# A change to a kernel

A Trainium2 kernel in raw Bass. Each change is traced through the code before it is run; then its result is given, and at the end why.

## The inputs

From the reference program:

~~~python
D_MODEL = 1024
BATCH = 1
SEQ = 256
DEPTH = 2
CHUNK = 64
Q_BLOCK = 128
PLE_DIM = 256
MLA_HEADS = 4
MLA_NOPE = 64
MLA_ROPE = 32
MLA_V = 64
MLA_Q_RANK = 192
MLA_KV_RANK = 128
ROPE_THETA = 10000.0
DIFF_HEADS = 4
DIFF_QK = 64
DIFF_V = 2 * DIFF_QK
SB_HEADS = 4
SB_D = 64
REL_BUCKETS = 32
REL_MAX_DIST = 128
N_EXPERTS = 16
N_GROUPS = 4
EXPERTS_PER_GROUP = N_EXPERTS // N_GROUPS
TOP_K = 2
D_EXPERT = 512
MLA_IN = MLA_Q_RANK + MLA_KV_RANK + MLA_ROPE
DIFF_IN = 2 * DIFF_HEADS * 2 * DIFF_QK + DIFF_HEADS * DIFF_V
SB_IN = 3 * SB_HEADS * SB_D
D_IN = MLA_IN + DIFF_IN + SB_IN
D_MIX = MLA_HEADS * MLA_V + DIFF_HEADS * DIFF_V + SB_HEADS * SB_D
DEEPNORM_ALPHA = (2 * DEPTH) ** 0.25
DEEPNORM_BETA = (8 * DEPTH) ** -0.25
EPS = 1e-5
NEG_INF = -1e30
GLA_HEADS = 4
GLA_DK = 128
GLA_DV = 128
GLA_QK = GLA_HEADS * GLA_DK
GLA_V = GLA_HEADS * GLA_DV
GLA_GATE_RANK = 16
GLA_GATE_NORM = 16.0
GLA_CHUNK = 64
GMLP_GROUPS = 4
GMLP_GROUP_CH = 128
GMLP_CHUNK = 128
MOBA_HEADS = 4
def setup_inputs(seed=0):
    out = dict(first_inputs(seed))
    for name, value in second_inputs(seed + 1).items():
        if name != "x":
            out[name + "_2"] = value
    return out
def setup_inputs(seed=0):
    import zlib
    import numpy as np
    out = dict(_drawn_inputs(seed))
    spreads = {}
    factors = {'mla_q_norm': 8.0,
     'mla_kv_norm': 4.767,
     'w_gate_up_2': 2.763,
     'b_gate_2': 7.772,
     'gla_norm_w_2': 27.333,
     'gmlp_ln_g_2': 51.629,
     'gmlp_ln_b_2': 48.596,
     'gmlp_b_s_2': 2.992}
    for name, (base, spread) in spreads.items():
        noise = np.random.default_rng([zlib.crc32(name.encode()), seed]).standard_normal(out[name].shape)
        drawn = base * np.exp(spread * noise) if base else spread * noise
        out[name] = __import__('jax').numpy.asarray(drawn.astype(out[name].dtype))
    for name, factor in factors.items():
        out[name] = (out[name] * factor).astype(out[name].dtype)
    return out
~~~

## The kernel

This version passes the check below. Parts that the changes do not touch are left out, as marked.

~~~python
from contextlib import ExitStack
import numpy as np
import concourse.mybir as mybir
F32 = mybir.dt.float32
F32R = mybir.dt.float32r
I32 = mybir.dt.int32
ALU = mybir.AluOpType
ACT = mybir.ActivationFunctionType
AX = mybir.AxisListType
P = 128
SLOTS = P // 2
GROUP = 4
S = 256
NT = S // P
D = 1024
KD = D // P
# ... lines 17 to 78 left out
def weight_plan(a):
# ... lines 80 to 117 left out
    for l in range(DEPTH):
# ... lines 119 to 140 left out
        cols("ff1 0", a["w_ff1_2"][l], 0)
        for i in range(16):
            if i + 1 < 16:
                cols(f"ff1 {i + 1}", a["w_ff1_2"][l], 256 * (i + 1))
# ... lines 145 to 167 left out
    def mark(self, name, *label, by=1):
        self.count[name] = self.count.get(name, 0) + by
        if label:
            self.value[name, label] = self.count[name]
        return self.sem(name), by
# ... lines 173 to 176 left out
    def at(self, name, *label):
        return self.sem(name), self.value[name, label] if self.counted else 1
    def now(self, name):
        return self.sem(name), self.count.get(name, 0)
class Banks:
# ... lines 182 to 187 left out
        for sig, old in sorted({f for b in banks for f in self.former[b]}):
# ... lines 189 to 193 left out
    def take(self, pe, label, by, n=1, among=8):
        b = self.turn % among
        if b + n > among:
            b = 0
        self.turn = b + n
        return self.hold(pe, label, list(range(b, b + n)), by)
    def wait_free(self, pe, bank):
        for sig, label in sorted({f for f in self.former[bank] if f}):
            pe.wait_ge(*self.signals.at(sig, label))
    def of(self, label):
        return self.first.get(label, 0)
# ... lines 205 to 212 left out
def build(nc, a, out):
    with ExitStack() as ctx:
# ... lines 215 to 219 left out
        sig = Signals(lambda name: ctx.enter_context(nc.semaphore(name)))
        banks = Banks(sig)
# ... lines 222 to 231 left out
        hT = (sb("hT_hi", [P, KD, S], F32R), sb("hT_lo", [P, KD, S], F32R))
# ... lines 233 to 252 left out
        PS = ctx.enter_context(nc.psum_tensor("PS", [P, 8, 512], F32))
        ident = const[:, C_IDENT:C_IDENT + P]
        tri, ones = const[:, C_TRI:C_TRI + P], const[:, C_ONES:C_ONES + P]
        before = const[:, C_SBKEEP:C_SBKEEP + P]
# ... lines 257 to 268 left out
        def one_bank(b, n):
            return PS[:, b, :].rearrange("p (h s) -> p h s", h=n)
# ... lines 271 to 399 left out
        def transpose(pe, o, i):
            n = i.shape[0]
            return pe.transpose(o, i, const[0:n, C_IDENT:C_IDENT + n])
        def project_T(pe, names, x, by, KC=KD, among=8, between=None, norm=None):
            for name in names:
                u = use(pe, name)
                b = banks.take(pe, name, by, among=among)
                for j in range(u.n // P):
                    if j and between is not None:
                        take_steps(between, 2)
                    for k in range(KC):
                        if norm and j == 0 and k % 4 == 0:
                            pe.wait_ge(*sig.at("dve_took", f"{norm} T1{k // 4}"))
                        if u.u == j == 0 and k == 4:
                            pe.wait_ge(*sig.at("w_hi", u.u, 1))
                            pe.wait_ge(*sig.at("xT_dve", 1))
                            lo_ready(pe, u)
                        last = weights_still(pe, PS[:, b, j * S:(j + 1) * S], u, at_k(u.pair, k, j * P, (j + 1) * P),
                                             at_k(x, k, 0, S), k == 0, k == KC - 1, j == k == 0)
                last.then_inc(*sig.mark("ps", name))
        def project_T_wide(pe, names, x, by, KC=KD, among=8):
            for name in names:
                u = use(pe, name)
                for c in range(2):
                    b = banks.take(pe, f"{name} c{c}", by, among=among)
# ... lines 425 to 431 left out
        def project_rows(pe, label, names, n, x, by, among=8, at=None, between=None, norm=None):
            if norm:
                keep_clock(pe, banks.turn % among, 8)
                turn_tile(pe, norm, 0)
            b = [banks.hold(pe, f"{label} t{t}", (at[t],), by) if at else banks.take(pe, f"{label} t{t}", by, among=among)
                 for t in range(NT)]
            k0 = 0
            for name in names:
                if k0 and between is not None:
                    between()
                u = use(pe, name)
                if norm:
                    keep_clock(pe, banks.turn % among, 4)
                for t in range(NT):
                    if norm and t:
                        turn_tile(pe, norm, 1)
                    for k in range(u.k):
                        kk = k0 + k
                        if norm and kk % 4 == 0:
                            pe.wait_ge(*sig.at("dve_took", f"{norm} T{t}{kk // 4}"))
                        last = rows_still(pe, PS[:, b[t], 0:n], u, at_k(x, kk, t * P, (t + 1) * P), at_k(u.pair, k, 0, n),
                                          kk == 0, kk == KD - 1, t == k == 0)
                    if t == 0 and name == names[-1]:
                        last.then_inc(*sig.mark("ps", f"{label} t0"))
# ... lines 456 to 458 left out
        def accumulate_rows(pe, names, x, k_of, label, first, final, ready=(), turns=False, midway=None):
# ... lines 460 to 464 left out
            for group in groups:
                for t in range(NT):
# ... lines 467 to 469 left out
                    for i, name in enumerate(group):
# ... lines 471 to 485 left out
                        elif sp:
                            last.then_inc(*sig.mark("ps", f"{label} t0"))
# ... lines 488 to 490 left out
        def project_tiles(pe, names, x, by, among=8, norm=None):
            for name in names:
                u = use(pe, name)
                if norm:
                    turn_tile(pe, norm, 0)
                b = banks.take(pe, name, by, among=among)
                if norm:
                    keep_clock(pe, banks.turn % among, 4)
                for t in range(NT):
                    if norm and t:
                        turn_tile(pe, norm, 1)
                    for k in range(KD):
                        if norm and k % 4 == 0:
                            pe.wait_ge(*sig.at("dve_took", f"{norm} T{t}{k // 4}"))
                        last = rows_still(pe, PS[:, b, t * S:(t + 1) * S], u, at_k(x, k, t * P, (t + 1) * P),
                                          at_k(u.pair, k, 0, S), k == 0, k == KD - 1, t == k == 0)
                    if norm and t == 0:
                        last.then_inc(*sig.mark("ps", f"{name} t0"))
                last.then_inc(*sig.mark("ps", name))
# ... lines 510 to 517 left out
        def rows_to_T(pe, label, first=0):
            for t in range(NT):
                keep_clock(pe, banks.turn % 4, 8 if t else first)
                turn_tile(pe, label, t)
# ... lines 522 to 537 left out
        def scores(pe, label, t, kq, at=None):
            n, nb = seg(t)[1], 1 if t == 0 else 2
            b = banks.take(pe, label, "act_took", n=nb) if at is None else banks.hold(
# ... lines 541 to 563 left out
        def turned_hi(act, label, t):
            for half in range(2):
                name = f"{label} T{t}{half}"
                act.wait_ge(*sig.at("ps", name))
                hi_part(act, hT[0][turned_slices(t, half)], one_bank(banks.of(name), 4)).then_inc(*sig.mark("hT_hi", name))
        def turned_lo(dve, label, t):
            for half in range(2):
                name, sl = f"{label} T{t}{half}", turned_slices(t, half)
                dve.wait_ge(*sig.at("hT_hi", name))
                lo_part(dve, hT[1][sl], one_bank(banks.of(name), 4), hT[0][sl]).then_inc(*sig.mark("dve_took", name))
# ... lines 574 to 576 left out
        def norm_vector(dve, label, scale, turned=True):
            for t in range(NT):
# ... lines 579 to 586 left out
                elif turned:
# ... lines 588 to 600 left out
            if turned:
# ... lines 602 to 607 left out
        def norm_scalar(act, label, turned=True):
            for t in range(NT):
                norm_squares(act, label, t)
                if turned:
# ... lines 612 to 689 left out
        def tables_scalar(act):
# ... lines 691 to 695 left out
            for i in range(16):
# ... lines 697 to 705 left out
                yield
# ... lines 707 to 711 left out
            yield
# ... lines 713 to 716 left out
        def tables_vector(dve):
            c = "tab_dve"
            def angles(blk):
# ... lines 720 to 722 left out
                for part in range(2):
# ... lines 724 to 727 left out
                    yield
# ... lines 729 to 731 left out
                    yield
# ... lines 733 to 736 left out
                    yield
# ... lines 738 to 740 left out
            yield
# ... lines 742 to 747 left out
            yield
            dve.wait_ge(*sig.at("tab_pool", "positions"))
            first_angles = angles(0)
            for i in range(16):
# ... lines 752 to 759 left out
                yield
# ... lines 761 to 767 left out
            yield
# ... lines 769 to 772 left out
            yield
# ... lines 774 to 786 left out
        def tables_tensor(pe):
            pe.wait_ge(*sig.at("tab_dve", "bias steps"))
            for i in range(16):
                b = banks.take(pe, f"bias {i}", "act_took", n=2)
# ... lines 791 to 796 left out
                yield
# ... lines 798 to 834 left out
        def tensor_block1(pe, tables, l):
# ... lines 836 to 842 left out
            else:
                project_rows(pe, n_("mla 0"), L("mla 0"), 256, hT, "act_took", among=4, norm=f"ln2 {l - 1}")
            project_T(pe, L("diff q0"), hT, "act_took")
            project_T(pe, L("diff q1"), hT, "act_took")
            for name in ("diff k0", "diff k1"):
                take_steps(tables, 2)
                project_T(pe, L(name), hT, "act_took", between=tables)
            take_steps(tables, 2)
            if l == 0:
                project_rows(pe, n_("mla 0"), L("mla 0"), 256, hT, "act_took")
            take_steps(tables, 2)
            u = use(pe, n_("mla 1"))
            b = banks.take(pe, n_("mla 1 r"), "act_took")
            for k in range(KD):
                last = weights_still(pe, PS[0:96, b, 0:S], u, at_k(u.pair, k, 0, 96), at_k(hT, k, 0, S), k == 0,
# ... lines 858 to 864 left out
            b = banks.take(pe, n_("kr swap"), "dve_took")
            pe.matmul(PS[64:96, b, 0:S], swap32, kraw, start=True, stop=True).then_inc(*sig.mark("ps", n_("kr swap")))
            b = banks.take(pe, n_("mla 1 c"), "act_took")
# ... lines 868 to 872 left out
            project_T(pe, L("sb q"), hT, "act_took")
# ... lines 874 to 881 left out
            project_T(pe, L("sb k"), hT, "act_took")
            for t in range(NT):
                pe.wait_ge(*sig.at("mla_dve", n_(f"rows {t}")))
                b = banks.take(pe, n_(f"crow T{t}"), "act_took")
# ... lines 886 to 888 left out
            project_rows(pe, n_("sb v"), L("sb v"), 256, hT, "act_took", at=(3, 0))
# ... lines 890 to 917 left out
            project_rows(pe, n_("diff v"), L("diff v0", "diff v1"), 512, hT, "act_took", at=(6, 7))
            pe.wait_ge(*sig.at("act_took", n_("diff") + " turn0"))
            pe.wait_ge(*sig.at("dve_took", n_("diff") + " turn1"))
            for t in range(NT):
                pe.wait_ge(*sig.at("act_took", n_("diff v") + f" t{t}"))
                b = banks.hold(pe, n_(f"diff o{t}"), (2 + t,), "act_took")
                for hd in range(4):
                    o = one_bank(b, 4)[:, hd, :]
# ... lines 926 to 972 left out
            for half in range(2):
                for t in range(NT):
                    b = banks.take(pe, n_(f"ple proj {half}{t}"), "act_took", among=4)
# ... lines 976 to 982 left out
        def scalar_block1(act, feed, tables, l):
            L = lambda *names: tuple(f"{n} {l}" for n in names)
            n_ = lambda name: f"{name} {l}"
            copy = lambda o, i: act.activation(o, i, ACT.Copy)
            into = lambda dst: lambda view, c: copy(dst[:, c:c + 2, :], view)
            def first_rows():
                rows_takes(act, feed, n_("mla 0"), L("mla 0"), "act_took", lambda view, t: copy(crow[:, t, 0:256], view[:, 0:256]))
# ... lines 990 to 1006 left out
            copy(kraw, PS[64:96, banks.of(n_("mla 1 r")), 0:S])
            copy(latent_T, PS[0:64, banks.of(n_("mla 1 r")), 0:S]).then_inc(*sig.mark("act_took", n_("mla 1 r")))
            take_steps(tables, 2)
            act.wait_ge(*sig.at("ps", n_("mla 1 c")))
            copy(crow[:, :, 256:320], PS[:, banks.of(n_("mla 1 c")), 0:128].rearrange("p (t n) -> p t n", t=NT)).then_inc(
# ... lines 1012 to 1033 left out
            copy(sqkT[:, 2:4, :], PS[:, banks.of(n_("sb k")), :].rearrange("p (j s) -> p j s", j=2)).then_inc(
# ... lines 1035 to 1045 left out
            rows_takes(act, feed, n_("sb v"), L("sb v"), "act_took",
                       lambda view, t: copy(sv[:, t, :, :], view[:, 0:256].rearrange("p (h d) -> p h d", h=4)))
            act.wait_ge(*sig.at("ps", n_("mla v")))
            copy(mv.rearrange("p t h d -> p (t h d)"), PS[:, banks.of(n_("mla v")), :]).then_inc(
# ... lines 1050 to 1053 left out
            copy(k4[0:64, :, 0, :], kview[0:64, :, :])
            copy(k4[0:64, :, 1, :], kview[64:128, :, :]).then_inc(*sig.mark("act_took", n_("mla k")))
            act.wait_ge(*sig.at("ps", n_("mla qv")))
            copy(qf[0:64, :, :], two_banks(banks.of(n_("mla qv")))[0:64, :, :]).then_inc(*sig.mark("act_took", n_("mla qv")))
            turn_takes(act, n_("diff"), 6, 0, AT, copy).then_inc(*sig.mark("act_took", n_("diff") + " turn0"))
# ... lines 1059 to 1067 left out
            rows_takes(act, feed, n_("diff v"), L("diff v1"), "act_took",
                       lambda view, t: copy(dv[:, t, :, :], view.rearrange("p (h d) -> p h d", h=4)))
            act.activation(mem(9216, 1), col(COL_NHALF), ACT.Exp)
            for t in range(NT):
                act.wait_ge(*sig.at("ps", n_(f"diff o{t}")))
                copy(orow1[:, t, :, :], one_bank(banks.of(n_(f"diff o{t}")), 4)).then_inc(*sig.mark("act_took", n_(f"diff o{t}")))
# ... lines 1074 to 1083 left out
            for t in range(NT):
                act.wait_ge(*sig.at("ps", n_(f"diff y{t}")))
                step(act, "act_took", act.activation(y_raw[t], one_bank(banks.of(n_(f"diff y{t}")), 4), ACT.Copy,
# ... lines 1087 to 1090 left out
            hi_part(act, opa[0][:, 6:8, :], one_bank(banks.of(n_("sb y")), 2)).then_inc(*sig.mark("act_took", n_("sb y")))
# ... lines 1092 to 1095 left out
            turn_takes(act, n_("mla"), 0, 0, MT, copy).then_inc(*sig.mark("act_took", n_("mla") + " turn0"))
            feed(n_("w_o 3"))
            act.wait_ge(*sig.at("ps", n_("mla y")))
            hi_part(act, opa[0][:, 0:2, :], one_bank(banks.of(n_("mla y")), 2)).then_inc(*sig.mark("act_took", n_("mla y")))
            feed(n_("w_o 0"))
            norm_squares(act, n_("ln1"), 0)
            for half in range(2):
                for t in range(NT):
                    name = n_(f"ple proj {half}{t}")
                    act.wait_ge(*sig.at("ps", name))
                    copy(ple[:, t, 512 * half:512 * half + 512], PS[:, banks.of(name), :]).then_inc(*sig.mark("act_took", name))
# ... lines 1107 to 1111 left out
        def vector_block1(dve, feed, tables, l):
            L = lambda *names: tuple(f"{n} {l}" for n in names)
            n_ = lambda name: f"{name} {l}"
            copy = dve.tensor_copy
# ... lines 1116 to 1140 left out
            step(dve, "dve_took", dve.tensor_tensor(kr2, PS[64:96, banks.of(n_("kr swap")), 0:S], sin1[64:96, :], ALU.mult),
                 n_("kr swap"))
# ... lines 1143 to 1193 left out
            step(dve, "dve_took", dve.tensor_tensor(qr2, qv[96:128, :, :], bcast_mid(sin1[96:128, :], 4), ALU.mult), n_("mla qv"))
            dve.wait_ge(*sig.now(c))
            dve.tensor_tensor(qf[64:96, :, :], qr, qr2, ALU.add).then_inc(*sig.mark(c, n_("q rope")))
            turn_takes(dve, n_("diff"), 2, 1, AT, copy).then_inc(*sig.mark("dve_took", n_("diff") + " turn1"))
# ... lines 1198 to 1242 left out
            lo_part(dve, opa[1][:, 6:8, :], one_bank(banks.of(n_("sb y")), 2), opa[0][:, 6:8, :]).then_inc(
# ... lines 1244 to 1246 left out
            turn_takes(dve, n_("mla"), 2, 1, MT, copy).then_inc(*sig.mark("dve_took", n_("mla") + " turn1"))
# ... lines 1248 to 1251 left out
            lo_part(dve, opa[1][:, 0:2, :], one_bank(banks.of(n_("mla y")), 2), opa[0][:, 0:2, :]).then_inc(
# ... lines 1253 to 1294 left out
        def tensor_experts(pe, l):
            n_ = lambda name: f"{name} {l}"
            u = use(pe, n_("ple gate 0"))
            gate0 = banks.take(pe, n_("ple gate 0"), "act_took", among=4)
            def first_gate(t):
                for k in range(KD):
                    if k % 4 == 0:
                        pe.wait_ge(*sig.at("dve_took", n_("ln1") + f" T{t}{k // 4}"))
                    last = rows_still(pe, PS[:, gate0, t * S:(t + 1) * S], u, at_k(hT, k, t * P, (t + 1) * P),
# ... lines 1304 to 1309 left out
            b = banks.take(pe, n_("router"), "act_took", among=4)
            for t in range(NT):
                if t:
                    pe.wait_ge(*sig.at("dve_took", n_("ln1") + " T11"))
                for k in range(KD):
                    last = product_stacked(pe, PS[0:32, b, t * P:(t + 1) * P], rw_both[:, k, :],
                                           at_k(hT, k, t * P, (t + 1) * P), k == 0, k == KD - 1)
# ... lines 1317 to 1319 left out
            b = banks.take(pe, n_("router T"), "act_took", among=4)
# ... lines 1321 to 1324 left out
            project_tiles(pe, (n_("ple gate 1"), n_("ple gate 2")), hT, "act_took", among=4)
            pe.wait_ge(*sig.at("route_dve", n_("gate")))
            b = banks.take(pe, n_("counts"), "dve_took", among=4)
# ... lines 1328 to 1332 left out
            project_tiles(pe, (n_("ple gate 3"),), hT, "act_took", among=4)
            def turn_slots():
                b = banks.take(pe, n_("slot T"), "dve_took", among=4)
# ... lines 1336 to 1338 left out
            def spread(e_):
                b = banks.take(pe, n_(f"rows {e_}"), "dve_took", among=4)
# ... lines 1341 to 1344 left out
            def pick(group):
                pe.wait_ge(*sig.at("moe_dve", n_(f"columns {group}")))
                for kk in range(KD // 2):
                    b = banks.take(pe, n_(f"pick {group} {kk}"), "dve_took" if kk % 2 else "act_took", among=4)
# ... lines 1349 to 1355 left out
                b = banks.take(pe, n_(f"pick gate {group}"), "dve_took", among=4)
# ... lines 1357 to 1363 left out
            def gate_and_up(e_, i):
                if i == 0:
                    banks.take(pe, n_(f"gate up {e_}"), "act_took", among=4)
# ... lines 1367 to 1378 left out
            def turn_hidden(e_):
                b = banks.take(pe, n_(f"turn {e_}"), "dve_took", among=4)
# ... lines 1381 to 1384 left out
            def down(e_):
                b = banks.take(pe, n_(f"down {e_}"), "dve_took", among=4)
# ... lines 1387 to 1396 left out
            def add_to_tokens(e_):
                pe.wait_ge(*sig.at("dve_took", n_(f"rows {e_ - e_ % 2}")))
                for part in range(2):
                    pe.wait_ge(*(sig.at("dve_took", n_(f"down {e_}")) if part else sig.at("moe_act", n_(f"down {e_}"))))
                    for t in range(NT):
# ... lines 1402 to 1406 left out
                        if t == 0 and part == 1 and e_ == N_EXP - 1:
                            last.then_inc(*sig.mark("ps", n_("ln2") + " t0"))
# ... lines 1409 to 1435 left out
        def scalar_experts(act, feed, l):
# ... lines 1437 to 1469 left out
            def turn_hidden(e_):
# ... lines 1471 to 1474 left out
                act.activation(sil, one_bank(banks.of(name), 4)[:, :, 0:SLOTS], ACT.Silu).then_inc(
# ... lines 1476 to 1498 left out
        def route_vector(dve, l):
# ... lines 1500 to 1506 left out
            def first_max(vals, n, found):
                step(dve, c, dve.tensor_reduce(c2, vals, AX.X, ALU.max))
                step(dve, c, dve.tensor_tensor(found, vals, col1.to_broadcast([P, NT, n]), ALU.is_equal))
                yield
                step(dve, c, dve.tensor_tensor(found, found, bcast_mid(const[:, C_RANK + 16 - n:C_RANK + 16], NT), ALU.mult))
                step(dve, c, dve.tensor_reduce(c2, found, AX.X, ALU.max))
                yield
                step(dve, c, dve.tensor_tensor(found, found, col1.to_broadcast([P, NT, n]), ALU.is_equal))
                yield
            dve.wait_ge(*sig.at("act_took", n_("router T")))
            step(dve, c, dve.tensor_tensor(sel, sc, bcast_mid(rb_row[:, :], NT), ALU.add))
            yield
            for d0, w_, o_ in ((1, 3, 0), (2, 2, 3), (3, 1, 5)):
                step(dve, c, dve.tensor_tensor(p6[:, :, o_:o_ + w_], s4[:, :, 0:w_], s4[:, :, d0:d0 + w_], ALU.add))
                yield
            step(dve, c, dve.tensor_reduce(g8, p6, AX.X, ALU.max))
            yield
            yield from first_max(gs, 4, ig)
# ... lines 1525 to 1527 left out
            yield
            yield from first_max(sel, 16, pick1)
            step(dve, c, dve.tensor_scalar(slot, pick1, NEG, None, ALU.mult))
            step(dve, c, dve.tensor_tensor(sel, sel, slot, ALU.add))
            yield
            yield from first_max(sel, 16, pick2)
            step(dve, c, dve.tensor_tensor(pick1, pick1, pick2, ALU.add))
            step(dve, c, dve.tensor_tensor(gate, pick1, sc, ALU.mult))
            yield
# ... lines 1537 to 1539 left out
            yield
# ... lines 1541 to 1547 left out
            dve.tensor_reduce(most, PS[:, b, 32:48], AX.X, ALU.max).then_inc(*sig.mark("dve_took", n_("counts")))
# ... lines 1549 to 1552 left out
        def vector_experts(dve, feed, l):
# ... lines 1554 to 1582 left out
            def hot_rows(e_):
                dve.wait_ge(*sig.at("ps", n_(f"spread {e_}")))
                dve.tensor_scalar(from_slot, one_bank(banks.of(n_(f"rows {e_}")), 2), col(COL_PART), None,
# ... lines 1586 to 1590 left out
                    dve.tensor_copy(picked_to(group, kk), PS[:, banks.of(name), :]).then_inc(*sig.mark("dve_took", name))
                name = n_(f"pick gate {group}")
                dve.wait_ge(*sig.at("ps", name))
                dve.tensor_copy(gate_of(group), PS[:, banks.of(name), 0:GROUP]).then_inc(*sig.mark("dve_took", name))
                if group + 1 < N_EXP // GROUP:
                    hot_columns(group + 1)
            def turn_hidden(e_):
                name = n_(f"turn {e_}")
                dve.wait_ge(*sig.at("moe_act", n_(f"silu {e_}")))
                dve.tensor_tensor(hid_e[e_ % 2], sil, one_bank(banks.of(name), 4)[:, :, SLOTS:P], ALU.mult).then_inc(
# ... lines 1601 to 1610 left out
            dve.tensor_copy(gT[:, :], PS[0:16, banks.of(n_("slot T")), 0:S]).then_inc(*sig.mark("dve_took", n_("slot T")))
# ... lines 1612 to 1727 left out
        relu_t = [mem(512 * i, 512).rearrange("p (c s) -> p c s", c=2) for i in range(2)]
# ... lines 1729 to 1731 left out
        def tensor_block2(pe, l):
            L = lambda *names: tuple(f"{n} {l}" for n in names)
            n_ = lambda name: f"{name} {l}"
            project_tiles(pe, L("gla v0"), hT, "act_took", among=4, norm="ln2 1" if l == 0 else "ln2b 0")
            project_tiles(pe, L("gla v1"), hT, "act_took")
            project_T(pe, L("gla q0", "gla q1"), hT, "act_took")
            pe.wait_ge(*sig.at("lr_dve", l))
            b = banks.take(pe, n_("lr T"), "act_took")
            for k in range(KD):
                last = product_stacked(pe, PS[0:32, b, 0:S], rw_both[:, k, :], at_k(hT, k, 0, S), k == 0, k == KD - 1)
            last.then_inc(*sig.mark("ps", n_("lr T")))
            project_T(pe, L("gla k0"), hT, "dve_took")
            pe.wait_ge(*sig.at("params_in", n_("lr")))
            pe.wait_ge(*sig.at("act_took", n_("lr T")))
            b = banks.take(pe, n_("gate pre"), "act_took", n=2)
# ... lines 1747 to 1749 left out
            project_T(pe, L("gla k1"), hT, "dve_took")
            project_T(pe, L("gla g0", "gla g1", "gmlp u0"), hT, "act_took")
            pe.wait_ge(*sig.at("gla_dve", n_("k decayed")))
            for t in range(NT):
                b = banks.take(pe, n_(f"kd T{t}"), "dve_took")
# ... lines 1755 to 1757 left out
            project_T(pe, L("gmlp u1"), hT, "act_took")
            pe.wait_ge(*sig.at("gla_dve", n_("k grown")))
            b = banks.take(pe, n_("gla at"), "act_took")
# ... lines 1761 to 1768 left out
            for c in range(3):
                b, r0 = banks.take(pe, n_(f"gla kv{c}"), "dve_took"), 64 * (c % 2)
                for hd in range(4):
                    last = pe.matmul(one_bank(b, 4)[:, hd, :], kdr[r0:r0 + 64, c // 2, hd, :], gv[r0:r0 + 64, c // 2, hd, :],
                                     start=True, stop=True)
                last.then_inc(*sig.mark("ps", n_(f"gla kv{c}")))
            def gla_rows(t):
# ... lines 1776 to 1778 left out
                b = banks.take(pe, n_(f"gla o{t}"), "act_took")
                for hd in range(4):
                    o = one_bank(b, 4)[:, hd, :]
# ... lines 1782 to 1789 left out
            project_rows(pe, n_("gmlp v"), L("gmlp v0", "gmlp v1"), 512, hT, "act_took", between=lambda: gla_rows(0))
            gla_rows(1)
            project_T(pe, L("mix q0", "mix q1"), hT, "act_took")
            pe.wait_ge(*sig.at("gla_dve", n_("rows")))
            for t in range(NT):
                b = banks.take(pe, n_(f"gla y{t}"), "dve_took")
# ... lines 1796 to 1798 left out
            def swap(dst, w):
                pe.wait_ge(*sig.at("act_took", n_(f"mix {w}1")))
                b = banks.take(pe, n_(f"mix {w} swap"), "dve_took", n=2)
# ... lines 1802 to 1805 left out
            project_T(pe, L("mix k0"), hT, "act_took")
            swap(mq, "q")
            project_T(pe, L("mix k1"), hT, "act_took")
            project_rows(pe, n_("mix v"), L("mix v0", "mix v1"), 512, hT, "act_took", between=lambda: swap(mk, "k"))
            pe.wait_ge(*sig.at("gmlp_dve", n_("v norm")))
            pe.wait_ge(*sig.at("gmlp_pool", n_("causal")))
            b = banks.take(pe, n_("gmlp vs"), "dve_took", n=2)
            for g_ in range(4):
                for n in range(NT):
                    last = pe.matmul(two_banks(b)[:, g_, n * P:(n + 1) * P], vz[:, n, g_ * P:(g_ + 1) * P], sg_ws[:, g_, :],
                                     start=True, stop=True)
            last.then_inc(*sig.mark("ps", n_("gmlp vs")))
            pe.wait_ge(*sig.at("mix_dve", n_("k rope")))
            for t in range(NT):
                scores(pe, n_(f"mix s{t}"), t, lambda hd, t, n: (mq[:, hd, t * P:(t + 1) * P], mk[:, hd, 0:n]))
            def gate_and_branch(i):
                for half in range(2):
                    project_T(pe, L(f"branch gate {i}{half}0", f"branch gate {i}{half}1"), hT, "act_took")
                pe.wait_ge(*sig.at("opb_dve", n_(f"branch {i}")))
                project_T_wide(pe, L(f"branch {i}0", f"branch {i}1"), opb, "dve_took", KC=4)
            gate_and_branch(0)
            turn_probs(pe, n_("mix"), MIX, (4, 6), sig.at("mix_dve", n_("mix s1") + " probs"))
            gate_and_branch(1)
            pe.wait_ge(*sig.at("act_took", n_("mix") + " turn0"))
            pe.wait_ge(*sig.at("dve_took", n_("mix") + " turn1"))
            b = banks.take(pe, n_("mix y"), "act_took opb_dve", n=2, among=4)
            for hd in range(4):
                last = values_T(pe, PS[:, b + hd // 2, (hd % 2) * S:(hd % 2 + 1) * S], mvv, MTT, hd)
            last.then_inc(*sig.mark("ps", n_("mix y")))
            gate_and_branch(2)
# ... lines 1836 to 1847 stand in the diff
            accumulate_rows(pe, L(f"ff2 {N_STAGE - 2}", f"ff2 {N_STAGE - 1}"), opa, 4, n_("ln2b"), False, True,
                            [sig.at("ff_dve", n_(f"up {i}")) for i in (N_STAGE - 2, N_STAGE - 1)], turns=True)
        def scalar_block2(act, feed, l):
            L = lambda *names: tuple(f"{n} {l}" for n in names)
            n_ = lambda name: f"{name} {l}"
            copy = lambda o, i: act.activation(o, i, ACT.Copy)
            into = lambda dst: lambda view, c: copy(dst[:, c:c + 2, :], view)
            through = lambda dst, f: lambda view, c: act.activation(dst[:, c:c + 2, :], view, f)
            into_rows = lambda dst: lambda view, t: copy(dst[:, t, :, :], view.rearrange("p (h d) -> p h d", h=4))
            for i, name in enumerate(L("gla v0", "gla v1")):
                feed(name)
                act.wait_ge(*sig.at("ps", name))
                copy(gv[:, :, 2 * i:2 * i + 2, :], PS[:, banks.of(name), :].rearrange("p (t h d) -> p t h d", t=NT, h=2)).then_inc(
                    *sig.mark("act_took", name))
            feed(n_("gla q0"))
            act.wait_ge(*sig.at("params_in", n_("lr")))
            hi_part(act, lr_s[0][:, :, :], lr_raw).then_inc(*sig.mark("lr_act", l))
            for i, name in enumerate(L("gla q0", "gla q1")):
                if i:
                    feed(name)
                act.wait_ge(*sig.at("ps", name))
                into(gq)(PS[:, banks.of(name), :].rearrange("p (j s) -> p j s", j=2), 2 * i).then_inc(*sig.mark("act_took", name))
            feed(n_("gla k0"))
            act.wait_ge(*sig.at("ps", n_("lr T")))
            copy(lrT[0:32, :], PS[0:32, banks.of(n_("lr T")), 0:S]).then_inc(*sig.mark("act_took", n_("lr T")))
# ... lines 1873 to 1895 left out
            copy(at_, one_bank(banks.of(n_("gla at")), 8)).then_inc(*sig.mark("act_took", n_("gla at")))
            def gla_rows(t):
                act.wait_ge(*sig.at("ps", n_(f"gla o{t}")))
                step(act, "act_took", copy(orow2[:, t, :, :], one_bank(banks.of(n_(f"gla o{t}")), 4)), n_(f"gla o{t}"))
# ... lines 1900 to 1924 left out
            for t in range(NT):
                k0, n = seg(t)
                softmax_scalar(act, n_(f"mix s{t}"), t, MIX_SCALE, st_mix[t], MIX[:, :, k0:k0 + n], "mix_dve")
            def gate_and_branch(i):
                for half in range(2):
                    if i:
                        act.wait_ge(*(sig.at("merge_dve", n_(f"merged {i - 1} {half}2")) if i > 1 else
                                      sig.at("dve_took", n_(f"branch 0{half}") + " c1")))
                    project_takes(act, feed, L(f"branch gate {i}{half}0", f"branch gate {i}{half}1"), "act_took",
                                  through(sigT[half], ACT.Sigmoid))
                feed(*L(f"branch {i}0", f"branch {i}1"))
            gate_and_branch(0)
            act.wait_ge(*sig.at("ps", n_("branch 01")))
            act.wait_ge(*sig.at("gmlp_dve", n_("y")))
            hi_part(act, opb[0][:, :, :], zT).then_inc(*sig.mark("opb_act", n_("branch 1")))
            turn_takes(act, n_("mix"), 4, 0, MTT, copy).then_inc(*sig.mark("act_took", n_("mix") + " turn0"))
            gate_and_branch(1)
            act.wait_ge(*sig.at("ps", n_("branch 11")))
            act.wait_ge(*sig.at("ps", n_("mix y")))
            hi_part(act, opb[0][:, :, :], two_banks(banks.of(n_("mix y")))).then_inc(*sig.mark("act_took", n_("mix y")))
            gate_and_branch(2)
            for i in range(2):
                act.wait_ge(*sig.at("merge_dve", n_(f"merged 2 {i}2")))
                hi_part(act, opa[0][:, 4 * i:4 * i + 4, :], mT[:, 4 * i:4 * i + 4, :]).then_inc(
                    *sig.mark("merge_act", n_(f"split {i}")))
# ... lines 1950 to 1963 stand in the diff
                    q = 2 * (i % 4)
                    hi_part(act, opa[0][:, q:q + 2, :], relu2[i % 2]).then_inc(*sig.mark("ff_act", n_(f"up {i}")))
                if 0 < i < N_STAGE:
                    feed(n_(f"ff2 {i - 1}"))
            norm_scalar(act, n_("ln2b"), turned=l + 1 < DEPTH)
            feed(n_(f"ff2 {N_STAGE - 1}"))
        def vector_block2(dve, feed, l):
            L = lambda *names: tuple(f"{n} {l}" for n in names)
            n_ = lambda name: f"{name} {l}"
            into = lambda dst: lambda view, c: dve.tensor_copy(dst[:, c:c + 2, :], view)
            feed(*L("gla v0", "gla v1", "gla q0"))
            dve.wait_ge(*sig.at("lr_act", l))
            lo_part(dve, lr_s[1][:, :, :], lr_raw, lr_s[0][:, :, :]).then_inc(*sig.mark("lr_dve", l))
            feed(*L("gla q1", "gla k0"))
            def take_k(i):
                name = n_(f"gla k{i}")
                dve.wait_ge(*sig.at("ps", name))
                into(gk)(PS[:, banks.of(name), :].rearrange("p (j s) -> p j s", j=2), 2 * i).then_inc(*sig.mark("dve_took", name))
            take_k(0)
            feed(n_("gla k1"))
            c = "gla_dve"
            dve.wait_ge(*sig.at("act_took", n_("gate pre")))
            dve.scalar_tensor_tensor(ebp, la, -1.0, la, ALU.mult, ALU.max).then_inc(*sig.mark(c, n_("gate size")))
            take_k(1)
            dve.wait_ge(*sig.at("gla_act", n_("log")))
# ... lines 1989 to 2004 left out
            for t in range(NT):
                dve.wait_ge(*sig.at("ps", n_(f"kd T{t}")))
                dve.tensor_copy(kdr[:, t, :, :], one_bank(banks.of(n_(f"kd T{t}")), 4)).then_inc(
                    *sig.mark("dve_took", n_(f"kd T{t}")))
            feed(n_("gmlp u1"))
            for ch in range(3):
                dve.wait_ge(*sig.at("ps", n_(f"gla kv{ch}")))
                view = one_bank(banks.of(n_(f"gla kv{ch}")), 4)
# ... lines 2013 to 2041 left out
            for t in range(NT):
                s = slice(t * P, (t + 1) * P)
                dve.wait_ge(*sig.at("ps", n_(f"gla y{t}")))
                dve.scalar_tensor_tensor(yT[:, :, s], one_bank(banks.of(n_(f"gla y{t}")), 4), b2cols[:, l, 4:5], sgT[:, :, s],
# ... lines 2046 to 2049 left out
            for t in range(NT):
# ... lines 2051 to 2053 left out
                dve.tensor_tensor(v, v, sg_b, ALU.add).then_inc(*sig.mark(c, n_("v norm")))
# ... lines 2055 to 2059 left out
                step(dve, "dve_took", dve.tensor_tensor(tmpr[0:32, :, :], two_banks(banks.of(n_(f"mix {w} swap")))[0:32, :, :],
                                                        sin, ALU.mult), n_(f"mix {w} swap"))
# ... lines 2062 to 2074 left out
                dve.tensor_tensor(zT[:, :, s], vs[:, :, s], sg_bs, ALU.add).then_inc(*sig.mark("dve_took", n_("gmlp vs")))
# ... lines 2076 to 2083 left out
            def gate_and_branch(i):
                for half in range(2):
                    feed(*L(f"branch gate {i}{half}0", f"branch gate {i}{half}1"))
                for half in range(2):
# ... lines 2088 to 2091 left out
                    for c in (0, 2):
                        name = n_(f"branch {i}{half}") + f" c{c // 2}"
                        view = one_bank(banks.of(name), 2)
                        m, s = mT[:, 4 * half + c:4 * half + c + 2, :], sigT[half][:, c:c + 2, :]
                        dve.wait_ge(*sig.at("ps", name))
                        if i == 0:
                            dve.tensor_tensor(m, view, s, ALU.mult).then_inc(*sig.mark("dve_took", name))
                        else:
                            step(dve, "dve_took", dve.tensor_tensor(s, view, s, ALU.mult), name)
                            dve.wait_ge(*sig.now("merge_dve"))
                            dve.tensor_tensor(m, m, s, ALU.add).then_inc(*sig.mark("merge_dve", n_(f"merged {i} {half}{c}")))
            def split_merged(i):
                dve.wait_ge(*sig.at("merge_act", n_(f"split {i}")))
                lo_part(dve, opa[1][:, 4 * i:4 * i + 4, :], mT[:, 4 * i:4 * i + 4, :], opa[0][:, 4 * i:4 * i + 4, :]).then_inc(
                    *sig.mark("merge_dve", n_(f"split {i}")))
            gate_and_branch(0)
            dve.wait_ge(*sig.at("opb_act", n_("branch 1")))
            lo_part(dve, opb[1][:, :, :], zT, opb[0][:, :, :]).then_inc(*sig.mark("opb_dve", n_("branch 1")))
            turn_takes(dve, n_("mix"), 6, 1, MTT, dve.tensor_copy).then_inc(*sig.mark("dve_took", n_("mix") + " turn1"))
            gate_and_branch(1)
            dve.wait_ge(*sig.at("act_took", n_("mix y")))
            lo_part(dve, opb[1][:, :, :], two_banks(banks.of(n_("mix y"))), opb[0][:, :, :]).then_inc(
                *sig.mark("opb_dve", n_("branch 2")))
            sig.also("opb_dve", n_("mix y"))
            gate_and_branch(2)
            split_merged(1)
            feed(*L("w_out 0", "w_out 1", "w_out 2"))
            norm_vector(dve, n_("ln1b"), ALPHA)
            feed(n_("w_out 3"))
# ... lines 2121 to 2127 stand in the diff
                    dve.wait_ge(*sig.at("ff_act", n_(f"up {i}")))
                    lo_part(dve, opa[1][:, q:q + 2, :], relu2[i % 2], opa[0][:, q:q + 2, :]).then_inc(
                        *sig.mark("ff_dve", n_(f"up {i}")))
                if 0 < i < N_STAGE:
                    feed(n_(f"ff2 {i - 1}"))
            norm_vector(dve, n_("ln2b"), ALPHA, turned=l + 1 < DEPTH)
            feed(n_(f"ff2 {N_STAGE - 1}"))
        def gpsimd_block2(pool, l):
            L = lambda *names: tuple(f"{n} {l}" for n in names)
            n_ = lambda name: f"{name} {l}"
            pool.wait_ge(*sig.at("act_took", n_("gla at")))
            for r0 in (0, 64):
                half = at_[r0:r0 + 64, :, :]
                pool.affine_select(out=half, in_=half, compare_op=ALU.is_ge, fill=0.0, base=0, pattern=[[0, 8], [1, 64]],
                                   channel_multiplier=-1).then_inc(*sig.mark("gla_pool", n_("lower half")))
                pool.wait_ge(*sig.now("gla_pool"))
            pool.wait_ge(*sig.at("gla_dve", n_("var")))
            rstd(pool, so2[:, 16:24], so2[:, 8:16]).then_inc(*sig.mark("gla_pool", n_("rstd")))
            pool.wait_ge(*sig.at("params_in", n_("gmlp")))
            pool.affine_select(out=sg_ws, in_=sg_ws, compare_op=ALU.is_ge, fill=0.0, base=0, pattern=[[0, 4], [1, P]],
                               channel_multiplier=-1).then_inc(*sig.mark("gmlp_pool", n_("causal")))
            for t in range(NT):
                pool.wait_ge(*sig.at("gmlp_dve", n_(f"var {t}")))
                rstd(pool, sz[t][:, 4:5], sz[t][:, 3:4]).then_inc(*sig.mark("gmlp_pool", n_(f"rstd {t}")))
            norm_gpsimd(pool, n_("ln1b"))
# ... lines 2153 to 2168 left out
        def before_unit(sp, name, l):
# ... lines 2170 to 2196 left out
            if name == "w_out 0":
                sp.wait_ge(*sig.at("dve_took", f"gmlp vs {l}"))
                norm_params(sp, f"ln1b {l}", a["ln1_g_2"][l], a["ln1_b_2"][l])
            if name == "ff1 4":
                sp.wait_ge(*sig.at("norm_dve", f"ln1b {l} new1"))
                norm_params(sp, f"ln2b {l}", a["ln2_g_2"][l], a["ln2_b_2"][l])
        def sync_program(sp):
# ... lines 2204 to 2211 left out
            for l, end in enumerate(ends):
# ... lines 2213 to 2217 left out
                yield
                sync_again(sp, l)
                yield
# ... lines 2221 to 2229 left out
            yield
        def tensor_program(pe):
            tables = tables_tensor(pe)
            for l in range(DEPTH):
                tensor_block1(pe, tables, l)
                tensor_experts(pe, l)
                yield
                tensor_again(pe, l)
                yield
# ... lines 2239 to 2242 left out
            yield
        def scalar_program(act):
            feed, tables = Feed(act, split_scalar), tables_scalar(act)
            for i in range(2):
                act.wait_ge(*sig.at("x_in", "all"))
                hi_part(act, hT[0][:, 4 * i:4 * i + 4, :], x_raw[:, 4 * i:4 * i + 4, :]).then_inc(*sig.mark("xT_act", i))
            for l in range(DEPTH):
                scalar_block1(act, feed, tables, l)
                scalar_experts(act, feed, l)
                yield
                scalar_again(act, l)
                yield
# ... lines 2255 to 2257 left out
            yield
        def vector_program(dve):
            feed, tables = Feed(dve, split_vector), tables_vector(dve)
            dve.memset(bias8[:, 0, 0:2 * P], 1.0).then_inc(*sig.mark("warm", "tile"))
            for i in range(2):
                dve.wait_ge(*sig.at("xT_act", i))
                lo_part(dve, hT[1][:, 4 * i:4 * i + 4, :], x_raw[:, 4 * i:4 * i + 4, :],
                        hT[0][:, 4 * i:4 * i + 4, :]).then_inc(*sig.mark("xT_dve", i))
            for l in range(DEPTH):
# ... lines 2267 to 2269 left out
                yield
                vector_again(dve, l)
                yield
# ... lines 2273 to 2275 left out
            yield
        def gpsimd_program(pool):
            for l in range(DEPTH):
                gpsimd_block1(pool, l)
                gpsimd_experts(pool, l)
                yield
                gpsimd_again(pool, l)
                yield
# ... lines 2284 to 2286 left out
            yield
# ... lines 2288 to 2306 left out
        sig.restart(counted=True)
# ... lines 2308 to 2332 left out
~~~

## The check

Each version is built for the chip and then run in the instruction-level simulator with its race detector on. The run must end, and the outputs must be finite and agree with the reference within bounds. A version can fail by a data race, a semaphore race, a deadlock, NaN or inf, wrong values, a read of memory that it has not written, or a refusal by the build. The simulator fills memory that was never written with NaN and refuses most reads of bytes that still belong to an earlier tile.

## Change 1, to the kernel above

~~~diff
--- before.py
+++ after.py
@@ -1836,12 +1836,19 @@
             for i in range(2):
                 pe.wait_ge(*sig.at("merge_dve", n_(f"split {i}")))
                 accumulate_rows(pe, L(f"w_out {2 * i}", f"w_out {2 * i + 1}"), opa, 4 * i, n_("ln1b"), i == 0, i == 1, turns=i == 1)
-            rows_to_T(pe, n_("ln1b"))
             banks.turn = 0
-            project_T(pe, L("ff1 0"), hT, "act_took", among=4, norm=n_("ln1b"))
+            project_tiles(pe, L("ff1 0"), hT, "act_took", among=4, norm=n_("ln1b"))
+            def turn_first():
+                b = banks.take(pe, n_("ff1 0 turned"), "act_took", among=4)
+                pe.wait_ge(*sig.at("act_took", n_("ff1 0")))
+                for t in range(NT):
+                    for c in range(2):
+                        last = transpose(pe, PS[:, b, c * S + t * P:c * S + (t + 1) * P], relu_t[1][:, t, c * P:(c + 1) * P])
+                last.then_inc(*sig.mark("ps", n_("ff1 0 turned")))
+                yield
             for i in range(N_STAGE):
                 if i + 1 < N_STAGE:
-                    project_T(pe, L(f"ff1 {i + 1}"), hT, "act_took", among=4)
+                    project_T(pe, L(f"ff1 {i + 1}"), hT, "act_took", among=4, between=turn_first() if i == 0 else None)
                 if i < N_STAGE - 2:
                     pe.wait_ge(*sig.at("ff_dve", n_(f"up {i}")))
                     accumulate_rows(pe, L(f"ff2 {i}"), opa, 2 * (i % 4), n_("ln2b"), i == 0, False)
@@ -1950,14 +1957,21 @@
             feed(*L("w_out 0", "w_out 1", "w_out 2"))
             norm_scalar(act, n_("ln1b"))
             feed(n_("w_out 3"))
+            up_of = lambda i: n_(f"ff1 {i}" if i else "ff1 0 turned")
             for i in range(N_STAGE + 1):
                 if i < N_STAGE:
                     feed(n_(f"ff1 {i}"))
-                    act.wait_ge(*sig.at("ps", n_(f"ff1 {i}")))
+                    if i == 0:
+                        act.wait_ge(*sig.at("ps", n_("ff1 0") + " t0"))
+                        copy(relu_t[1][:, 0, :], PS[:, banks.of(n_("ff1 0")), 0:S])
+                        act.wait_ge(*sig.at("ps", n_("ff1 0")))
+                        copy(relu_t[1][:, 1, :], PS[:, banks.of(n_("ff1 0")), S:2 * S]).then_inc(
+                            *sig.mark("act_took", n_("ff1 0")))
+                    act.wait_ge(*sig.at("ps", up_of(i)))
                     if i > 1:
                         act.wait_ge(*sig.at("ff_dve", n_(f"up {i - 2}")))
-                    act.activation(relu_t[i % 2], one_bank(banks.of(n_(f"ff1 {i}")), 2), ACT.Relu).then_inc(
-                        *sig.mark("act_took", n_(f"ff1 {i}")))
+                    act.activation(relu_t[i % 2], one_bank(banks.of(up_of(i)), 2), ACT.Relu).then_inc(
+                        *sig.mark("act_took", up_of(i)))
                     act.wait_ge(*sig.at("ff_dve", n_(f"square {i}")))
                     if i > 3:
                         act.wait_ge(*sig.at("ps", n_(f"ff2 {i - 4}")))
@@ -2121,7 +2135,7 @@
             for i in range(N_STAGE + 1):
                 if i < N_STAGE:
                     feed(n_(f"ff1 {i}"))
-                    dve.wait_ge(*sig.at("act_took", n_(f"ff1 {i}")))
+                    dve.wait_ge(*sig.at("act_took", n_(f"ff1 {i}" if i else "ff1 0 turned")))
                     dve.tensor_tensor(relu2[i % 2], relu_t[i % 2], relu_t[i % 2], ALU.mult).then_inc(
                         *sig.mark("ff_dve", n_(f"square {i}")))
                     q = 2 * (i % 4)
~~~

### Trace

1. The hunks, in order.
 - Tensor queue: `rows_to_T` goes and `ff1 0` moves from `project_T` to `project_tiles(... norm=n_("ln1b"))`, so one bank holds token rows. `turn_first` adds four transposes from `relu_t[1]` into a new bank `ff1 0 turned`, passed as `between` to `ff1 1`.
 - Scalar queue: two copies from the `ff1 0` bank into `relu_t[1]`, behind `ps` "ff1 0 t0" and `ps` "ff1 0". The Relu for i = 0 then reads `ff1 0 turned`.
 - Vector queue: the square for i = 0 waits on `act_took` "ff1 0 turned".

2. Does removing `rows_to_T` lose the turning of the normalised rows? `project_tiles` calls `turn_tile(pe, norm, 0)` before its take and `turn_tile(pe, norm, 1)` at t = 1. Both tiles are still turned, and every fourth k waits for `dve_took` "ln1b T{t}{k // 4}". `keep_clock` calls differ in count; its body is left out. The turning is still there.

3. Banks. The reset `banks.turn = 0` now precedes the turns. `turned_hi` names two banks per tile, T{t}0 and T{t}1, each read with `one_bank(..., 4)`. Taking one bank per half among four, T00 and T01 get 0 and 1, `ff1 0` gets 2, and T10 and T11 get 3 and 0. `ff1 1` then takes 1 and `ff1 0 turned` takes 2, whose former holder is freed by `act_took` "ff1 0". That increment hangs on the second copy, and `turn_first` waits on it too. `ff1 2` takes 3. The body of `turn_tile` is left out, so the exact numbers are conditional, but `ff1 0` certainly has one bank for both tiles.

4. Names. `project_tiles` marks `f"{name} t0"` when `norm and t == 0`, giving "ff1 0 {l} t0"; the scalar queue asks for `n_("ff1 0") + " t0"`, the same string. "ff1 0 turned {l}" is marked in `ps` by the last transpose and in `act_took` by the Relu through `up_of(0)`. Every new wait has a producer under its name.

5. Layout. `ff1 0` puts token tile t, 256 features, at columns `t * S:(t + 1) * S`, so t = 0 is 0:256 and t = 1 is 256:512. The copies give `relu_t[1][:, t, :]`, [128, 256]. Transpose (t, c) reads features 128c to 128c + 127 and writes columns 256c + 128t for 128 columns: 0, 256, 128, 384 for (0,0), (0,1), (1,0), (1,1). Read as `one_bank(..., 2)`, that is [feature, c, token], the layout `project_T` gave. The values come out in the right place, and Relu after a transpose equals Relu before it.

6. Can the new order deadlock through weights? PE runs j = 0 of `ff1 1`, then the transposes, while ACT waits for "ff1 0 turned" before `feed(ff1 1)`. Does `feed(name)` prepare that very unit? In the base code `feed(n_("w_out 3"))` follows `norm_scalar(ln1b)`, while the norm needs the sum that includes `w_out 3`. If feed prepared its own unit, that would already be a cycle; so feed prepares a later unit. `ff1 1` is prepared by a feed no later than `feed(ff1 0)`, which precedes the new waits on both queues. `turn_first` waits for `act_took` "ff1 0", which needs only `ps` "ff1 0", already issued. No cycle appears.

7. Generator trips. `ff1 1` has `u.n // P` = 2 trips, so `take_steps(between, 2)` runs once, at j = 1; the first step emits all four transposes. They precede the increment of `ps` "ff1 1". For i ≥ 1, `between` is None.

8. Reuse of `relu_t[1]`. The copies write it, the transposes read it behind `act_took` "ff1 0", and the Relu of i = 1 overwrites it. Before that Relu, ACT has waited for `ps` "ff1 0 turned", so the transposes are complete. The Relu of i = 0 writes `relu_t[0]`, separate memory. Earlier tenants of that memory are mostly in omitted lines; the printed branch work precedes ln1b. Closed for the new readers.

9. Now the first copy. ACT runs `act.wait_ge(*sig.at("ps", n_("ff1 0") + " t0"))`, then reads `PS[:, banks.of(n_("ff1 0")), 0:S]`. After marking t0, PE goes on to `turn_tile(pe, norm, 1)`, waits for `dve_took` "ln1b T10", and writes `PS[:, b, S:2 * S]` in the same bank on the same 128 partitions. Columns are disjoint: bytes 0 to 1023 read, 1024 to 2047 written. Is there any wait holding the t = 1 matmuls until the copy is done?

10. Test. The first copy carries no increment; only the second does, and that one follows `ps` "ff1 0", after the t = 1 matmuls. The one take of the bank precedes t = 0. The k loop at t = 1 waits only on `dve_took`. That signal follows ACT's `turned_hi` work, which belongs to `norm_scalar`, issued before the copy, so it says nothing about the copy. In the other direction the copy waits only for t0. Nothing orders the two.

11. Do they meet in time? `norm_scalar` handles both tiles before the copy is issued. T10 can be released by DVE while ACT finishes T11; PE can then start t = 1 before ACT has done the 256-column copy. The Trainium skill's PSUM page says that two engines on one bank and quadrant collide even at disjoint columns, with nothing in hardware to arbitrate, so guarding must be by bank. The base reader of the same layout, `gla v0`, waits for the whole `ps` name. The split copy does not.

12. Weighing. Layout, names, weights and reuse of `relu_t[1]` close on printed lines. The copy of tile 0 against the matmuls of tile 1 in one PSUM bank is unordered both ways and may overlap at the first `ff1 0`. The forecast is a PSUM bank conflict, reported as a data race.

Verdict before the run: it fails with a data race (chance of passing: 17 in 100).

### Result

The version failed with a data race.

~~~text
PsumBankConflict: PSUM bank conflict (core 0): PE WRITE(PS) and the earlier Activation READ(PS) both use PSUM bank 0, partitions 0-31, and nothing orders them: the earlier instruction is Activation instruction #601 and engine PE is only synchronized with Activation instructions through #595.
Prior Instruction I-10252 : ACT Activation wait:S[ps]>=471 out=[dt.float32@arena_set+512:[[13568, 128], [1, 256]]] in=[dt.float32@PS_set:[[4096, 128], [1, 256]], 0, 1, 0] func=ActivationFunctionType.Copy 
Current Instruction I-14409 :  PE Matmult wait:S[dve_took]>=179 out=[dt.float32@PS_set+256:[[4096, 128], [1, 256]]] in=[dt.float32r@weights_hi_set+4096:[[6144, 128], [1, 256]], dt.float32r@hT_hi_set+128:[[2048, 128], [1, 128]]] start_tensor_calc=True stop_tensor_calc=False tile_size=(128, 128) tile_position=(0, 0) 
~~~

## Trying a fix

Steps 9 to 11 found this fault. The prior line, I-10252, is the first copy (`ps` >= 471, columns 0:256 to `relu_t[1]`). The current line, I-14409, is a tile 1 matmul at `PS_set+256`, bank 0, waiting on `dve_took` >= 179. The copy must wait for whole `ps` "ff1 0".

~~~diff
--- before.py
+++ after.py
@@ -1963,7 +1963,6 @@
                     feed(n_(f"ff1 {i}"))
                     if i == 0:
-                        act.wait_ge(*sig.at("ps", n_("ff1 0") + " t0"))
+                        act.wait_ge(*sig.at("ps", n_("ff1 0")))
                         copy(relu_t[1][:, 0, :], PS[:, banks.of(n_("ff1 0")), 0:S])
-                        act.wait_ge(*sig.at("ps", n_("ff1 0")))
                         copy(relu_t[1][:, 1, :], PS[:, banks.of(n_("ff1 0")), S:2 * S]).then_inc(
                             *sig.mark("act_took", n_("ff1 0")))
~~~

Both copies now follow the last matmul of `ff1 0`, and the next holder of its bank waits for `act_took` "ff1 0" behind the second copy. ACT waited for the same name before, so no new cycle arises; the tile 0 mark simply has no waiter here. The remaining risk is a hidden fault in the later transposes, the left-out weight feeding or an earlier tenant of `relu_t[1]`. The printed lines show none, so a pass is likely. Chance of passing: 87 in 100.

The patched version passed the check.

The run confirms that the copies behind whole `ps` "ff1 0" remove the bank conflict, and that the transposes, the weight order and `relu_t[1]` pass the check; the patched version was not run on a chip. The patch cures the fault. It gives up the overlap of the tile 0 copy with the tile 1 matmuls and leaves the rest of the change. No other printed place needs mending.

## Why change 1 failed

The deciding rule, in the message and on the Trainium skill's PSUM page, is that two engines must be ordered per bank and quadrant, not per address. By that page an overlap on a chip raises `PSUM_COLLISION` and corrupts reads; whether it would overlap there was not run.

The kernel before the change raised one `ps` mark after all of `ff1 0`, from `project_T`, and the scalar queue read the bank only behind that mark.

The trace in hindsight. The forecast was right, and by the real cause. Step 10 decided it.

Step 3 is false in "`ff1 0` gets 2": the message puts it in bank 0. The step rested on the unprinted body of `turn_tile` and flagged that; the finding needs only one bank for both tiles. Its claim that `ff1 0 turned` takes a bank "whose former holder is freed by `act_took` "ff1 0"" rested on the same count and is false too: after bank 0 for `ff1 0`, `take` gives bank 1 to `ff1 1` and bank 2 to `ff1 0 turned`, and `ff1 0` did not hold bank 2.

Step 6 inferred what `feed` prepares from the order of printed calls, since its body is left out, and step 8 left earlier tenants open. The patched version keeps the layout, transposes and weight order, so its simulator pass settles the doubts of steps 2, 5, 6 and 8 there.

To carry over. When a reader of a PSUM bank is moved to a signal raised partway through filling that bank, check that the writer's remaining matmuls into the 32-partition quadrants being read are ordered with the read, either held until it is done or finished before it starts, even if the columns are disjoint.
